# A change to a kernel

A Trainium2 kernel in Tile. Each change is traced through the code before it is run; then its result is given, and at the end why.

## The inputs

From the reference program:

~~~python
D_MODEL = 1024
BATCH = 1
SEQ = 1024
DEPTH = 1
GRID_W = 64
WIN_H_MAX = 8
WIN_W = 16
ATTN_HEADS = 8
ATTN_HEAD_DIM = 64
ATTN_WIDTH = ATTN_HEADS * ATTN_HEAD_DIM
DN_HEADS = 4
DN_HEAD_DIM = 128
DN_WIDTH = DN_HEADS * DN_HEAD_DIM
DN_CONV = 5
DN_CHUNK = 64
D_MIX = ATTN_WIDTH + DN_WIDTH
IN_COLS = 3 * ATTN_WIDTH + 4 * DN_WIDTH + 4 * DN_HEADS
N_GROUPS = 8
EXPERTS_PER_GROUP = 8
N_EXPERTS = N_GROUPS * EXPERTS_PER_GROUP
TOP_K_IN_GROUP = 2
D_EXPERT = D_MODEL // 4
MOE_BLOCK = 256
EPS = 1e-6
kernel_name = 'hybrid_na_gdn_hmoe_block'
_drawn_inputs = setup_inputs
def setup_inputs(seed: int = 0) -> dict:
    key = jax.random.key(seed)
    ks = jax.random.split(key, 24)
    f32 = jnp.float32
    nrm = lambda k, shape, s: jax.random.normal(k, shape, f32) * s
    gain = lambda k, shape: 1.0 + 0.01 * jax.random.normal(k, shape, f32)
    L = DEPTH
    dt = jnp.exp(jax.random.uniform(ks[9], (L, 2, DN_HEADS), f32, np.log(1e-3), np.log(1e-1)))
    return {
        'x': nrm(ks[0], (BATCH, SEQ, D_MODEL), 1.0),
        'ln1_g': gain(ks[1], (L, D_MODEL)),
        'w_in': nrm(ks[2], (L, D_MODEL, IN_COLS), D_MODEL ** -0.5),
        'attn_q_norm_g': gain(ks[3], (L, ATTN_HEAD_DIM)),
        'attn_k_norm_g': gain(ks[4], (L, ATTN_HEAD_DIM)),
        'attn_rpb': nrm(ks[5], (L, ATTN_HEADS, 2 * WIN_H_MAX - 1, 2 * WIN_W - 1), 0.1),
        'attn_out_norm_g': gain(ks[6], (L, ATTN_WIDTH)),
        'dn_conv_w': nrm(ks[7], (L, DN_CONV, 3 * DN_WIDTH), DN_CONV ** -0.5),
        'dn_a_log': jnp.log(jax.random.uniform(ks[8], (L, 2, DN_HEADS), f32, 1.0, 16.0)),
        'dn_dt_bias': dt + jnp.log(-jnp.expm1(-dt)),
        'dn_out_norm_g': gain(ks[10], (L, DN_HEAD_DIM)),
        'w_out': nrm(ks[11], (L, D_MIX, D_MODEL), D_MIX ** -0.5),
        'ln2_g': gain(ks[12], (L, D_MODEL)),
        'router_group_w': nrm(ks[13], (L, D_MODEL, N_GROUPS), D_MODEL ** -0.5),
        'router_group_b': nrm(ks[14], (L, N_GROUPS), 0.01),
        'router_expert_w': nrm(ks[15], (L, D_MODEL, N_EXPERTS), D_MODEL ** -0.5),
        'router_expert_b': nrm(ks[16], (L, N_EXPERTS), 0.01),
        'expert_w_gate': nrm(ks[17], (L, N_EXPERTS, D_MODEL, D_EXPERT), D_MODEL ** -0.5),
        'expert_w_up': nrm(ks[18], (L, N_EXPERTS, D_MODEL, D_EXPERT), D_MODEL ** -0.5),
        'expert_w_down': nrm(ks[19], (L, N_EXPERTS, D_EXPERT, D_MODEL), D_EXPERT ** -0.5),
    }
def setup_inputs(seed=0):
    import zlib
    import numpy as np
    out = dict(_drawn_inputs(seed))
    spreads = {}
    factors = {'ln1_g': 3.419,
     'attn_q_norm_g': 5.32,
     'attn_k_norm_g': 5.974,
     'attn_out_norm_g': 5.575,
     'dn_out_norm_g': 6.419,
     'ln2_g': 4.292,
     'router_group_b': 5.399,
     'router_expert_b': 6.69}
    for name, (base, spread) in spreads.items():
        noise = np.random.default_rng([zlib.crc32(name.encode()), seed]).standard_normal(out[name].shape)
        drawn = base * np.exp(spread * noise) if base else spread * noise
        out[name] = __import__('jax').numpy.asarray(drawn.astype(out[name].dtype))
    for name, factor in factors.items():
        out[name] = (out[name] * factor).astype(out[name].dtype)
    return out
~~~

## The kernel

This version passes the check below. Parts that the changes do not touch are left out, as marked.

~~~python
from contextlib import ExitStack
import concourse.bass as bass
import concourse.tile as tile
from concourse import mybir
from concourse.masks import make_identity
from concourse._compat import with_exitstack
F32 = mybir.dt.float32
F32R = mybir.dt.float32r
I32 = mybir.dt.int32
U32 = mybir.dt.uint32
AF = mybir.ActivationFunctionType
OP = mybir.AluOpType
BF16 = mybir.dt.bfloat16
AX = mybir.AxisListType
PSUM = bass.MemoryType.PSUM
DRAM = bass.MemoryType.DRAM
P = 128
S = 1024
D = 1024
NT = S // P
NK = D // P
AH, AD = 8, 64
DH, DD = 4, 128
CH = 64
NCH = S // CH
EPS = 1e-6
NEG = -1.0e30
CAP = 64
OOB = 65536.0
MW = 12
KC0 = (0, 8, 24, 32)
@with_exitstack
def tile_layer(ctx, tc, a, out, dbg=None):
    nc = tc.nc
    pe, act, dve, pool, sp = nc.tensor, nc.scalar, nc.vector, nc.gpsimd, nc.sync
    def dump(name, t):
        if dbg and name in dbg:
            sp.dma_start(dbg[name], t)
    cst = ctx.enter_context(tc.tile_pool(name="cst", bufs=1))
    dram = ctx.enter_context(tc.tile_pool(name="scr", bufs=1, space=DRAM))
    ident = cst.tile([P, P], F32, name="ident")
    make_identity(nc, ident)
    mhalf = cst.tile([P, 32], F32, name="mhalf")
    pool.memset(mhalf, -0.5)
    def rsqrt(dst, src):
        n = src.shape[1]
        pool.tensor_tensor(dst, src, mhalf[:, :n], op=OP.pow)
    mix = ExitStack()
    psF = mix.enter_context(tc.tile_pool(name="psF", bufs=3, space=PSUM))
    prj = ExitStack()
    hpool = prj.enter_context(tc.tile_pool(name="hpool", bufs=1))
    h_hi = hpool.tile([P, NK, S], F32R, name="h_hi")
    h_lo = hpool.tile([P, NK, S], F32R, name="h_lo")
    lng = ExitStack()
    dnp = lng.enter_context(tc.tile_pool(name="dnp", bufs=1, side="right"))
    qkT = dnp.tile([P, 2, DH, S], F32, name="qkT")
    wpl = prj.enter_context(tc.tile_pool(name="wpl", bufs=2))
    psP = ExitStack()
    psB = psP.enter_context(tc.tile_pool(name="psB", bufs=5, space=PSUM, side="right"))
    def load_split(src, cols):
        hi = wpl.tile([P, NK, 256], F32R, name="w_hi")[:, :, :cols]
        lo = wpl.tile([P, NK, 256], F32R, name="w_lo")[:, :, :cols]
        for k in range(0, NK, 2):
            raw = wpl.tile([P, 2, 256], F32, name="w_raw")[:, :, :cols]
            sp.dma_start(raw, src[:, k:k + 2])
            act.activation(hi[:, k:k + 2], raw, AF.Copy)
            dve.tensor_sub(lo[:, k:k + 2], raw, hi[:, k:k + 2].bitcast(F32))
        return hi, lo
    def mm3(dst, st, mv):
        n = len(st)
        for i in range(n):
            (sh, sl), (mh, ml) = st[i], mv[i]
            pe.matmul(dst, sh, mh, start=(i == 0), stop=False)
            pe.matmul(dst, sh, ml, start=False, stop=False)
            pe.matmul(dst, sl, mh, start=False, stop=(i == n - 1))
    e0 = ExitStack()
    xp = e0.enter_context(tc.tile_pool(name="xp", bufs=8, side="right"))
    xs = e0.enter_context(tc.tile_pool(name="xs", bufs=2, side="right"))
    ln1 = cst.tile([P, NK], F32, name="ln1")
    ss = cst.tile([P, 3, NT], F32, name="ss")
    hn = []
    for t in range(NT):
        xt = xp.tile([P, D], F32, name="xt")
# ... lines 84 to 87 left out
    for t in range(NT):
        xt = hn[t]
        sq = xs.tile([P, D], F32, name="sq")
# ... lines 91 to 97 left out
        if t % 4 == 3:
            t0 = t - 3
            for k in range(NK):
                pt = psB.tile([P, 4, P], F32, name="pB")
# ... lines 102 to 109 left out
    onesm = cst.tile([P, P], F32, name="onesm")
    pool.memset(onesm, 1.0)
    blk = dnp.tile([P, 2, 64], F32, name="blk")
# ... lines 113 to 115 left out
    sel = dnp.tile([P, 2, P], F32, name="sel")
# ... lines 117 to 119 left out
    tri = dnp.tile([P, 2, 64], F32, name="tri")
# ... lines 121 to 125 left out
    i64 = dnp.tile([P, 64], F32, name="i64")
    dve.tensor_copy(i64[0:64, :], ident[0:64, 0:64])
    dve.tensor_copy(i64[64:128, :], ident[64:128, 64:128])
    ag = dnp.tile([P, 2, DH], F32, name="ag")
# ... lines 130 to 132 left out
    convw = dnp.tile([P, 12, 5], F32, name="convw")
    act.dma_start(convw, a["convw"])
    qkg = cst.tile([P, 2], F32, name="qkg")
# ... lines 136 to 138 left out
    cv = dnw.enter_context(tc.tile_pool(name="cv", bufs=2))
    nat = dnw.enter_context(tc.tile_pool(name="nat", bufs=2))
    dabT = cv.tile([64, S], F32, name="acc")
    whi, wlo = load_split(a["w_dab"], 64)
    for n in range(2):
        pd = psF.tile([P, 512], F32, name="pA")
# ... lines 145 to 148 left out
    gt = dnp.tile([P, 10, NCH, DH], F32, name="gt")
    X, T1, T2, BETA, G, GC, EGC, DL, C1, C2 = (gt[:, i] for i in range(10))
    egl = dnp.tile([P, 2, NCH, DH], F32, name="egl")
    nE = dnp.tile([P, NCH, DH], F32, name="nE")
    def gates():
        pg = psB.tile([P, 512], F32, name="pB")
# ... lines 155 to 181 left out
        pc = psB.tile([P, 512], F32, name="pB")
# ... lines 183 to 193 left out
    k_d = dram.tile([S, DH, DD], F32, name="k_d")
    v_d = dram.tile([S, DH, DD], F32, name="v_d")
    SA_d = dram.tile([P, NCH, DH, 2, CH], F32, name="SA_d")
    kq = cst.tile([P, 4, NT, DH], F32, name="kq")
    cq = cst.tile([P, 3, NT, DH], F32, name="cq")
    KSS, QSS, NK1, RK = (kq[:, i] for i in range(4))
    def dn_mm(m, wsp):
        whi, wlo = (v[:, :, (m % 2) * P:(m % 2) * P + P] for v in wsp)
        raw = cv.tile([P, S + 4], F32, name="raw")
        pool.memset(raw[:, 0:2], 0.0)
        pool.memset(raw[:, S + 2:S + 4], 0.0)
        for n in range(2):
            pd = psF.tile([P, 512], F32, name="pA")
            mm3(pd, [(whi[:, k, :], wlo[:, k, :]) for k in range(NK)],
                [(h_hi[:, k, n * 512:(n + 1) * 512], h_lo[:, k, n * 512:(n + 1) * 512]) for k in range(NK)])
            act.activation(raw[:, 2 + n * 512:2 + (n + 1) * 512], pd, AF.Copy)
        return raw
    def dn_conv(m, raw):
        sec, h = divmod(m, 4)
        acc = cv.tile([P, S], F32, name="acc")
        act.activation(acc, raw[:, 0:S], AF.Copy, scale=convw[:, m, 0:1])
        for t in range(1, 5):
            dve.scalar_tensor_tensor(acc, raw[:, t:t + S], convw[:, m, t:t + 1], acc, op0=OP.mult, op1=OP.add)
        dst = qkT[:, sec, h, :] if sec < 2 else acc
        act.activation(dst, acc, AF.Silu)
        return dst
    def dn_turn(m, dst):
        sec, h = divmod(m, 4)
        for t in range(0, NT, 4):
            pt = psB.tile([P, 4, P], F32, name="pB")
            for j in range(4):
                pe.transpose(pt[:, j, :], dst[:, (t + j) * P:(t + j + 1) * P], ident)
            if sec < 2:
                sq = nat.tile([P, 4, P], F32, name="sq")
                act.activation(sq, pt, AF.Square)
                dve.tensor_reduce((KSS, QSS)[sec][:, t:t + 4, h], sq, axis=AX.X, op=OP.add)
            if sec != 1:
                nt = nat.tile([P, 4, P], F32, name="nt")
                if sec == 0:
                    act.activation(nt, pt, AF.Copy)
                else:
                    dve.tensor_tensor(nt, pt, NK1[:, t:t + 4, h, None].to_broadcast([P, 4, P]), op=OP.mult)
                pool.dma_start((k_d, v_d)[sec // 2].rearrange("(t p) h e -> p t h e", p=P)[:, t:t + 4, h], nt)
    dec = ExitStack()
    dcp = dec.enter_context(tc.tile_pool(name="dcp", bufs=1, side="right"))
    dc2 = dec.enter_context(tc.tile_pool(name="dc2", bufs=2, side="right"))
    de = dcp.tile([P, NCH, DH, CH], F32, name="de")
    def decay(n):
        dg = dc2.tile([P, 8, CH], F32, name="dg")
        gcb = GC[:, n:n + 2, :].rearrange("p n h -> p (n h)")[:, :, None].to_broadcast([P, 8, CH])
        pool.tensor_tensor(dg, i64[:, None, :].to_broadcast([P, 8, CH]), gcb, op=OP.mult)
        pr = psB.tile([P, 8, CH], F32, name="pB")
        pe.matmul(pr.rearrange("p a b -> p (a b)"), blk.rearrange("p a b -> p (a b)"),
                  dg.rearrange("p a b -> p (a b)"), start=True, stop=True)
        dve.tensor_tensor(dg, pr, gcb, op=OP.subtract)
        dn = de[:, n:n + 2].rearrange("p n h c -> p (n h) c")
        pool.affine_select(dn[0:64], dg[0:64], pattern=[[0, 8], [1, CH]], compare_op=OP.is_ge, fill=NEG,
# ... lines 251 to 254 left out
    def norms():
# ... lines 256 to 259 left out
        prk = psB.tile([P, 512], F32, name="pB")
# ... lines 261 to 268 left out
    def chunk_mats(n):
        dve.tensor_tensor(de[:, n:n + 2], de[:, n:n + 2], C1[:, n:n + 2, :, None].to_broadcast([P, 2, DH, CH]), op=OP.mult)
        cm = dc2.tile([P, 2, DH, 2, CH], F32, name="cm")
        for j in range(2):
            pG = psB.tile([P, DH, 2, CH], F32, name="pB")
            for hh in range(DH):
                for d in range(2):
                    c0 = step(d, n + j) * CH
                    pe.matmul(pG[d * 64:(d + 1) * 64, hh], qkT[:, 0, hh, c0:c0 + CH], qkT[:, :, hh, c0:c0 + CH],
                              start=True, stop=True)
            dve.tensor_tensor(cm[:, j], pG, de[:, n + j, :, None, :].to_broadcast([P, DH, 2, CH]), op=OP.mult)
        pool.dma_start(SA_d[:, n:n + 2], cm)
    last = None
    for m in range(12):
        if m % 2 == 0:
            wsp = load_split(a["w_dn"][m // 2], 256)
        raw = dn_mm(m, wsp)
        if m == 0:
            gates()
        if last is not None:
            dn_turn(m - 1, last)
        last = dn_conv(m, raw)
        if 1 <= m < 5:
            decay(4 * m - 4)
# ... lines 293 to 306 left out
    npool = prj.enter_context(tc.tile_pool(name="npool", bufs=2, reuse_waits="tile"))
    z_d = dram.tile([S, DH * DD], F32, name="z_d")
    av_d = dram.tile([S, AH * AD], F32, name="av_d")
    q_d = dram.tile([2, P, 2, 2, 2, S // 2], F32, name="q_d")
    kk_d = dram.tile([2, P, 2, 2, S], F32, name="kk_d")
    border = (2, 3, 0, 1, 6, 4, 7, 5)
    def nat_mm(tp, wsp):
        pd = psF.tile([P, 2, 256], F32, name="pA")
        for j in range(2):
            tk = slice((2 * tp + j) * P, (2 * tp + j + 1) * P)
            mm3(pd[:, j], [(h_hi[:, k, tk], h_lo[:, k, tk]) for k in range(NK)],
                [(wsp[0][:, k, :], wsp[1][:, k, :]) for k in range(NK)])
        return pd
    def nat_out(b, tp, pd):
        kind, half = divmod(b, 2)
        ev = npool.tile([P, 2, 256], F32, name="ev")
        act.activation(ev, pd, AF.Copy if kind else AF.Silu)
        dst = (z_d, av_d)[kind][tp * 256:(tp + 1) * 256, half * 256:(half + 1) * 256]
        act.dma_start(dst.rearrange("(j p) c -> p j c", p=P), ev)
    def nat_norm(pd):
        pv = pd.rearrange("p j (h e) -> p (j h) e", e=AD)
        qn = npool.tile([P, 8, AD], F32, name="qn")
        rs = npool.tile([P, 3, 8], F32, name="rsn")
        act.activation(qn, pv, AF.Square)
        dve.tensor_reduce(rs[:, 0], qn, axis=AX.X, op=OP.add)
        dve.tensor_scalar(rs[:, 1], rs[:, 0], 1.0 / AD, EPS, op0=OP.mult, op1=OP.add)
        rsqrt(rs[:, 2], rs[:, 1])
        dve.tensor_tensor(qn, pv, rs[:, 2, :, None].to_broadcast([P, 8, AD]), op=OP.mult)
        return qn
    def nat_turn(b, tp, qn):
        kind, half = divmod(b, 2)
        pt = psF.tile([P, 2, 2, P], F32, name="pA")
        for j in range(2):
            for c in range(2):
                dst = pt[:, c, j]
                if kind == 2:
                    dst = pt[:, c].rearrange("p j t -> p (j t)").rearrange("p (w r x) -> p r w x", w=4, r=4)[:, 2 * j:2 * j + 2]
                pe.transpose(dst, qn[:, j * 4 + c * 2:j * 4 + c * 2 + 2].rearrange("p h e -> p (h e)"), ident)
        gain = qkg[:, kind - 2:kind - 1]
        pf = pt.rearrange("p c j t -> p c (j t)")
        ev = npool.tile([P, 2, 2, 256], F32, name="ev2")
        act.activation(ev[:, 0].bitcast(F32R), pf, AF.Copy, scale=gain)
        dve.scalar_tensor_tensor(ev[:, 1], pf, gain, ev[:, 0], op0=OP.mult, op1=OP.subtract)
        if kind == 3:
            pool.dma_start(kk_d[half].rearrange("p i c t -> p (i c) t")[:, :, tp * 256:(tp + 1) * 256],
                           ev.rearrange("p i c t -> p (i c) t"))
        else:
            dst = q_d[half, :, tp // 2].rearrange("p i c (w y) -> p (i c w) y", w=4)
            pool.dma_start(dst[:, :, tp % 2 * 64:tp % 2 * 64 + 64], ev.rearrange("p i c (w y) -> p (i c w) y", w=4))
    ws = {b: load_split(a["w_nat"][b], 256) for b in border[:2]}
    scn = ExitStack()
    X_d = dram.tile([2, P, 2, 32, 32], F32, name="X_d")
    T_d = dram.tile([P, NCH, DH, CH], F32, name="T_d")
    NH = NCH * DH
    Sv = SA_d.rearrange("(d b r) n h s (e c) -> s d b e (n h) r c", d=2, b=2, e=2)[0]
    inv = ExitStack()
    cbp = inv.enter_context(tc.tile_pool(name="cbp", bufs=1, side="right"))
    cb = cbp.tile([P, NH, 32], F32, name="cb")
    pool.dma_start(cb[0:32], Sv[0, 0, 1].rearrange("m r c -> r m c"))
    pool.dma_start(cb[96:128], Sv[1, 1, 0].rearrange("m r c -> r m c"))
    with tc.tile_pool(name="sy", bufs=1, side="right") as sy:
        sa = sy.tile([P, 2, 32, 32], F32, name="sa")
        sf = sy.tile([P, 2, 32, 32], F32, name="sf")
        xt = sy.tile([P, 2, 32, 32], F32, name="xt")
        tmp = sy.tile([P, 512], F32, name="tmp")
        for b in range(2):
            pool.dma_start(sf[0:64, b], Sv[0, b, b])
            pool.dma_start(sa[64:128, b], Sv[1, b, b])
        act.activation(sa[0:64], sf[0:64].rearrange("p b j i -> p b i j"), AF.Copy)
        pool.memset(xt, 0.0)
        pool.memset(xt.rearrange("p b c r -> p b (c r)")[:, :, 0:1024:33], 1.0)
        for j in range(31):
            shape = [P, 2, j + 1, 31 - j]
            tv = tmp[:, :2 * (j + 1) * (31 - j)].rearrange("p (b c i) -> p b c i", b=2, c=j + 1)
            dve.tensor_tensor(tv, sa[:, :, None, j + 1:32, j].to_broadcast(shape),
                              xt[:, :, 0:j + 1, j:j + 1].to_broadcast(shape), op=OP.mult)
            xv = xt[:, :, 0:j + 1, j + 1:32]
            dve.tensor_tensor(xv, xv, tv, op=OP.subtract)
        act.activation(sf, xt.rearrange("p b c r -> p b r c"), AF.Copy)
        pool.dma_start(X_d[0], xt)
        act.dma_start(X_d[1], sf)
    with tc.tile_pool(name="ty", bufs=1, side="right") as ty:
        TT = ty.tile([P, NH, CH], F32, name="TT")
        XdT = ty.tile([P, NH, 32], F32, name="XdT")
        wt = ty.tile([P, NH, 32], F32, name="wt")
        pool.memset(TT[32:64, :, 0:32], 0.0)
        pool.memset(TT[64:96, :, 32:64], 0.0)
        for m0, m1 in ((0, 16), (16, 64)):
            for d in range(2):
                for b in range(2):
                    p0 = d * 64 + b * 32
                    pool.dma_start(TT[p0:p0 + 32, m0:m1, b * 32:b * 32 + 32],
                                   X_d[d, d * 64 + m0:d * 64 + m1, b].rearrange("m p q -> p m q"))
                    sp.dma_start(XdT[p0:p0 + 32, m0:m1], X_d[1 - d, d * 64 + m0:d * 64 + m1, b].rearrange("m p q -> p m q"))
        for g in range(4):
            ms = range(g * 16, g * 16 + 16)
            gs = slice(g * 16, g * 16 + 16)
            pw = psB.tile([P, 16, 32], F32, name="pB")
            for m in ms:
                pe.matmul(pw[32:64, m % 16], cb[0:32, m], XdT[0:32, m], start=True, stop=True)
                pe.matmul(pw[64:96, m % 16], cb[96:128, m], XdT[96:128, m], start=True, stop=True)
            act.activation(wt[32:64, gs], pw[32:64], AF.Copy)
            dve.tensor_copy(wt[64:96, gs], pw[64:96])
            px = psB.tile([P, 16, 32], F32, name="pB")
            for m in ms:
# ... lines 412 to 418 left out
    on_d = dram.tile([2, S, DH * DD], F32, name="on_d")
    sc1 = scn.enter_context(tc.tile_pool(name="sc1", bufs=1, side="right"))
    sc2 = scn.enter_context(tc.tile_pool(name="sc2", bufs=2, side="right"))
    psK = scn.enter_context(tc.tile_pool(name="psK", bufs=1, space=PSUM, side="right"))
    hf = [slice(d * 64, d * 64 + 64) for d in range(2)]
    atb = [sc1.tile([P, 2, DH, 2, CH], F32, name=f"at{i}") for i in range(2)]
    wb = [sc1.tile([P, DH, 2, DD], F32, name=f"w{i}") for i in range(2)]
# ... lines 426 to 429 left out
    for n in range(NCH):
        ch = [slice(step(d, n) * CH, step(d, n) * CH + CH) for d in range(2)]
        kn = sc2.tile([P, DH, DD], F32, name="kn")
        vn = sc2.tile([P, DH, DD], F32, name="vn")
        at, w = atb[n % 2], wb[n % 2]
# ... lines 435 to 440 left out
        kd = sc2.tile([P, DH, DD], F32, name="kd")
# ... lines 442 to 444 left out
        else:
            r = sc2.tile([P, DH, DD], F32, name="r")
            pk = psK.tile([P, DH, DD], F32, name="pk")
# ... lines 448 to 451 left out
        pw = psK.tile([P, DH, DD], F32, name="pw")
# ... lines 453 to 457 left out
        if n < NCH - 1:
            sn = sc2.tile([P, DH, 2, DD], F32, name="sn")
            for g in range(0, DH, 2):
                ps = psK.tile([P, 2, 2, DD], F32, name=f"ps{g}")
# ... lines 462 to 470 left out
        o = sc2.tile([P, DH, DD], F32, name="o")
        if n > 0:
            po = psK.tile([P, DH, DD], F32, name="po")
# ... lines 474 to 477 left out
        po = psK.tile([P, DH, DD], F32, name="po")
# ... lines 479 to 504 left out
    a1 = e4.enter_context(tc.tile_pool(name="a1", bufs=1, side="right", reuse_waits="tile"))
    a2 = e4.enter_context(tc.tile_pool(name="a2", bufs=2, side="right", reuse_waits="tile"))
    psQ = mix.enter_context(tc.tile_pool(name="psQ", bufs=2, space=PSUM, side="right", reuse_waits="tile"))
    aTs = [a1.tile([P, AH // 2, S // 2], F32, name="aT")]
    vw = a1.tile([P, 4, 4, AH * AD], F32, name="vw")
    for w in range(4):
        for r in range(4):
            src = av_d.rearrange("(g r c) f -> r c g f", g=4, r=4)[r, KC0[w]:KC0[w] + 32]
            sp.dma_start(vw[r * 32:(r + 1) * 32, w], src)
    blocks = [(half, pr, w, h) for half in range(2) for pr in range(AH // 2) for w in range(4) for h in range(2)]
    qks, lgs, bts, pvs, pTs = {}, {}, {}, {}, {}
    def load_qk(half, pr):
        q2 = a2.tile([P, 2, 512], F32R, name="q2")
        k2 = a2.tile([P, 2, 768], F32R, name="k2")
        kl = a2.tile([64, 2, 768], F32R, name="kl")
        heads = lambda v: v.rearrange("(h e) t -> e h t", h=2)
        ks = slice(half * 256, half * 256 + 768)
        for u in range(2):
            pool.dma_start(q2[u * 64:(u + 1) * 64], heads(q_d[pr // 2, :, half, u, pr % 2]))
            pool.dma_start(k2[u * 64:(u + 1) * 64], heads(kk_d[pr // 2, :, 0, pr % 2, ks]))
        pool.dma_start(kl, heads(kk_d[pr // 2, :, 1, pr % 2, ks]))
        qks[half, pr] = q2, k2, kl
    def attn_logits(i):
        half, pr, w, h = blocks[i]
        if w == 0 and h == 0:
            if i == 0:
# ... lines 531 to 533 left out
        if h == 0:
            bts[i // 2] = a2.tile([P, 2, 384], F32, name="bt")
            sp.dma_start(bts[i // 2], a["bias"][pr, w * 2 + half])
        q2, k2, kl = qks[half, pr]
        kv = lambda t: t.rearrange("p (r c) -> p r c", c=64)[:, :, KC0[w]:KC0[w] + 32]
        pq = psQ.tile([P, 384], F32, name="pq")
# ... lines 540 to 542 left out
        mx = a2.tile([P, 4], F32, name="mx", bufs=4)
        lg = lgs[i] = a2.tile([P, 384], F32, name="lg", bufs=4)
# ... lines 545 to 549 left out
    def attn_turn(i):
        lg = lgs.pop(i)
        pt = psQ.tile([P, 4, P], F32, name="pt")
        for g in range(3):
            pe.transpose(pt[:, g], lg[:, g * P:(g + 1) * P], ident)
        pTs[i] = a2.tile([P, 3, P], F32, name="pT")
        act.activation(pTs[i], pt[:, 0:3], AF.Copy)
    def attn_values(i):
        half, pr, w, h = blocks[i]
        if h == 0:
            pvs[i // 2] = psQ.tile([P, P], F32, name="pv", bufs=1)
        pv, pT, hc = pvs[i // 2], pTs.pop(i), (pr * 2 + h) * AD
        for g in range(3):
            pe.matmul(pv[h * 64:h * 64 + 64], vw[:, w, half + g, hc:hc + AD], pT[:, g], start=(g == 0), stop=(g == 2))
        if h == 1:
            av = aTs[half][:, pr].rearrange("p (r c) -> p r c", c=64)[:, :, w * 16:w * 16 + 16]
            return dve.tensor_copy(av, pv.rearrange("p (r c) -> p r c", c=16))
    for i in range(3):
# ... lines 568 to 570 left out
    atp = mix.enter_context(tc.tile_pool(name="atp", bufs=1, reuse_waits="tile"))
    aTs.append(atp.tile([P, AH // 2, S // 2], F32, name="aT"))
    rc = mix.enter_context(tc.tile_pool(name="rc", bufs=1, reuse_waits="tile"))
    o2 = mix.enter_context(tc.tile_pool(name="o2", bufs=2, reuse_waits="tile"))
    wop = mix.enter_context(tc.tile_pool(name="wop", bufs=1, reuse_waits="tile"))
    dng = rc.tile([P, 1], F32, name="dng")
    sp.dma_start(dng, a["dng"])
    aog = rc.tile([P, AH // 2], F32, name="aog")
    sp.dma_start(aog, a["aog"])
    def load_wo(half):
        hi = wop.tile([P, 4, D], F32R, name="wo_hi")
        lo = wop.tile([P, 4, D], F32R, name="wo_lo")
        for k in range(4):
            for n in range(0, D, 512):
                raw = wop.tile([P, 512], F32, name="wo_raw", bufs=2)
                sp.dma_start(raw, a["w_out"][:, half * 4 + k, n:n + 512])
                if half:
                    act.activation(hi[:, k, n:n + 512], raw, AF.Copy)
                    dve.tensor_sub(lo[:, k, n:n + 512], raw, hi[:, k, n:n + 512].bitcast(F32))
                else:
                    act.activation(hi[:, k, n:n + 512], raw, AF.Copy, scale=aog[:, k:k + 1])
                    dve.scalar_tensor_tensor(lo[:, k, n:n + 512], raw, aog[:, k:k + 1], hi[:, k, n:n + 512].bitcast(F32),
                                             op0=OP.mult, op1=OP.subtract)
        return hi, lo
    xd_d = dram.tile([S, D], F32, name="xd_d")
    dns = {}
    def dn_pre(t):
        tk = slice(t * P, (t + 1) * P)
        zt = o2.tile([P, DH, DD], F32, name="zt")
        sp.dma_start(zt.rearrange("p h e -> p (h e)"), z_d[tk])
        ot = o2.tile([P, DH, DD], F32, name="ot")
        ob = o2.tile([P, DH, DD], F32, name="ob")
        sp.dma_start(ot.rearrange("p h e -> p (h e)"), on_d[0, tk])
        sp.dma_start(ob.rearrange("p h e -> p (h e)"), on_d[1, tk])
        x2 = o2.tile([P, D], F32, name="x2", bufs=5)
        sp.dma_start(x2, a["x"][tk, :])
        dve.tensor_tensor(ot, ot, ob, op=OP.add)
        act.activation(ob, ot, AF.Square)
        ms = o2.tile([P, 3, DH], F32, name="ms")
        dve.tensor_reduce(ms[:, 0], ob, axis=AX.X, op=OP.add)
# ... lines 611 to 614 left out
        for h in range(DH):
            dve.scalar_tensor_tensor(ot[:, h], ot[:, h], ms[:, 2, h:h + 1], zt[:, h], op0=OP.mult, op1=OP.mult)
        dns[t] = ot, x2
    def dn_turn2(t):
        ot, x2 = dns[t]
        pt = psF.tile([P, DH, P], F32, name="pA")
        for h in range(DH):
            pe.transpose(pt[:, h], ot[:, h], ident)
        d_hi = o2.tile([P, DH, P], F32R, name="t_hi")
        d_lo = o2.tile([P, DH, P], F32R, name="t_lo")
        act.activation(d_hi, pt, AF.Copy, scale=dng)
        dve.scalar_tensor_tensor(d_lo, pt, dng, d_hi.bitcast(F32), op0=OP.mult, op1=OP.subtract)
        dns[t] = d_hi, d_lo, x2
    def dn_mm2(t):
        d_hi, d_lo, x2 = dns.pop(t)
        for n in range(2):
            pw = psF.tile([P, 512], F32, name="pA")
            cs = slice(n * 512, (n + 1) * 512)
            mm3(pw, [(d_hi[:, k], d_lo[:, k]) for k in range(4)], [(wo[0][:, k, cs], wo[1][:, k, cs]) for k in range(4)])
            dve.tensor_tensor(x2[:, cs], pw, x2[:, cs], op=OP.add)
        pool.dma_start(xd_d[t * P:(t + 1) * P], x2)
    tbl = dram.tile([64 * S, 4], I32, name="tbl")
    tblv = tbl.rearrange("(b p r) w -> b p r w", p=P, r=32)
    ln2 = rc.tile([P, 2, NK], F32, name="ln2")
    wr = rc.tile([P, NK, 72], F32, name="wr")
    br = rc.tile([P, 72], F32, name="br")
    iot = rc.tile([P, 64], F32, name="iot")
    tokc = rc.tile([P, NT], F32, name="tokc")
    before = rc.tile([P, P], BF16, name="before")
    onesb = rc.tile([P, P], BF16, name="onesb")
    oh = rc.tile([P, NT, 64], BF16, name="oh")
    x2_d = dram.tile([S, D], F32, name="x2_d")
    fa = rc.tile([P, 2, NT], F32, name="fa")
    def router_consts():
        pad = rc.tile([P, 32, 4], I32, name="pad")
# ... lines 650 to 654 left out
        sp.dma_start(wr, a["w_r"])
        dve.tensor_tensor(wr, wr, ln2[:, 0, :, None].to_broadcast([P, NK, 72]), op=OP.mult)
        sp.dma_start(br, a["b_r"].to_broadcast([P, 72]))
        pool.iota(iot, pattern=[[1, 64]], base=0, channel_multiplier=0, allow_small_or_imprecise_dtypes=True)
        pool.iota(tokc, pattern=[[P, NT]], base=0, channel_multiplier=1, allow_small_or_imprecise_dtypes=True)
        pool.memset(onesb, 1.0)
        pool.affine_select(before, onesb, pattern=[[1, P]], compare_op=OP.is_gt, fill=0.0, base=0, channel_multiplier=-1)
    aos, rts, placed = {}, {}, []
    def ao_pre(t):
        aT = aTs[t // 4][:, :, t % 4 * P:t % 4 * P + P]
        x2 = o2.tile([P, D], F32, name="x2", bufs=5)
        sp.dma_start(x2, xd_d[t * P:(t + 1) * P])
        sq = o2.tile([P, AH // 2, P], F32, name="zt")
        act.activation(sq, aT, AF.Square)
        a_hi = o2.tile([P, AH // 2, P], F32R, name="t_hi")
        a_lo = o2.tile([P, AH // 2, P], F32R, name="t_lo")
        act.activation(a_hi, aT, AF.Copy)
        dve.tensor_sub(a_lo, aT, a_hi.bitcast(F32))
        aos[t] = x2, sq, a_hi, a_lo
    def ao_mm(t):
        x2, sq, a_hi, a_lo = aos[t]
        tk = slice(t * P, (t + 1) * P)
        psa = psQ.tile([P, 384], F32, name="pq")
        for pr in range(AH // 2):
            pe.matmul(psa[:, 0:1], sq[:, pr], onesm[:, 0:1], start=(pr == 0), stop=(pr == 3))
        dve.tensor_scalar(fa[:, 0, t:t + 1], psa[:, 0:1], 1.0 / (AH * AD), EPS, op0=OP.mult, op1=OP.add)
        rsqrt(fa[:, 1, t:t + 1], fa[:, 0, t:t + 1])
        for n in range(2):
            pw = psF.tile([P, 512], F32, name="pA")
# ... lines 684 to 689 left out
    def router_turn(t):
        x2 = aos.pop(t)[0]
        rt = o2.tile([P, 64], F32, name="rt")
        xT = o2.tile([P, NK, P], F32, name="xTr")
        act.activation(xT.rearrange("p k t -> p (k t)"), x2, AF.Square, accum_out=rt[:, 0:1])
        dve.tensor_scalar(rt[:, 1:2], rt[:, 0:1], 1.0 / D, EPS, op0=OP.mult, op1=OP.add)
        rsqrt(rt[:, 2:3], rt[:, 1:2])
        for g in range(2):
            pt = psQ.tile([P, 4, P], F32, name="pt")
            for k in range(4):
                pe.transpose(pt[:, k], x2[:, (g * 4 + k) * P:(g * 4 + k + 1) * P], ident)
            if g == 0:
                act.activation(xT[:, g * 4:g * 4 + 4], pt, AF.Copy)
            else:
                dve.tensor_copy(xT[:, g * 4:g * 4 + 4], pt)
        rts[t] = rt, xT
    def router_pick(t):
        rt, xT = rts[t]
        pl = psQ.tile([P, 384], F32, name="pq")
        for k in range(NK):
            pe.matmul(pl[:, :72], xT[:, k], wr[:, k], start=(k == 0), stop=(k == NK - 1))
        lg = o2.tile([P, 72], F32, name="rlg")
        dve.scalar_tensor_tensor(lg, pl[:, :72], rt[:, 2:3], br, op0=OP.mult, op1=OP.add)
        mi = o2.tile([P, 2, 8], U32, name="mi")
        mf = o2.tile([P, 2, 8], F32, name="mf")
# ... lines 715 to 721 left out
        ig = o2.tile([P, 8, 8], F32, name="ig")
        dve.tensor_tensor(ig, lg[:, 8:72].rearrange("p (g j) -> p j g", g=8), rt[:, None, 24:32].to_broadcast([P, 8, 8]), op=OP.mult)
        dve.tensor_reduce(rt[:, 32:40], ig, axis=AX.X, op=OP.add)
        dve.max(rt[:, 40:48], rt[:, 32:40])
        dve.max_index(mi[:, 1], rt[:, 40:48], rt[:, 32:40])
        dve.tensor_copy(mf[:, 1], mi[:, 1])
        gk = o2.tile([P, 3, 2], F32, name="gk")
        GATE, EID, RNK = (gk[:, i] for i in range(3))
        dve.scalar_tensor_tensor(EID, gs.to_broadcast([P, 2]), 8.0, mf[:, 1, 0:2], op0=OP.mult, op1=OP.add)
        o64 = o2.tile([P, 2, 64], F32, name="o64")
        for c in range(2):
            dve.tensor_scalar(o64[:, c], iot, EID[:, c:c + 1], None, op0=OP.is_equal)
        dve.tensor_tensor(oh[:, t], o64[:, 0], o64[:, 1], op=OP.add)
        act.activation(rt[:, 5:6], rt[:, 40:41], AF.Exp, scale=-1.0, bias=rt[:, 41:42])
        dve.scalar_tensor_tensor(rt[:, 6:7], rt[:, 5:6], 1.0, rt[:, 4:5], op0=OP.add, op1=OP.mult)
        dve.reciprocal(GATE[:, 0:1], rt[:, 6:7])
        dve.tensor_tensor(GATE[:, 1:2], GATE[:, 0:1], rt[:, 5:6], op=OP.mult)
        row = o2.tile([P, 2, 4], I32, name="row", bufs=NT)
        rf = row.bitcast(F32)
        dve.tensor_copy(row[:, :, 0:2], tokc[:, t:t + 1, None].to_broadcast([P, 2, 2]))
        dve.tensor_copy(rf[:, :, 2], GATE)
        dve.tensor_copy(rf[:, :, 3], rt[:, 2:3].to_broadcast([P, 2]))
        rts[t] = o64, EID, RNK, row
    def router_rank(t):
        o64, EID, RNK, row = rts.pop(t)
        pn = psQ.tile([P, P], F32, name="pv", bufs=1)
# ... lines 748 to 752 left out
        slot = o2.tile([P, 2], I32, name="slot", bufs=NT)
        dve.scalar_tensor_tensor(slot, EID, float(S), RNK, op0=OP.mult, op1=OP.add)
        for c in range(2):
            ins = pool.indirect_dma_start(out=tbl, out_offset=bass.IndirectOffsetOnAxis(ap=slot[:, c:c + 1], axis=0),
                                          in_=row[:, c], in_offset=None)
            for i in placed:
                tc.declare_no_dep(ins.ins, i.ins, reason="every token and expert has its own slot")
            placed.append(ins)
    stages = ((ao_pre, 1), (ao_mm, 0), (router_turn, -1), (router_pick, -2), (router_rank, -3))
    tail = [(f, i + o) for i in range(-1, NT + 3) for f, o in stages if 0 <= i + o < NT]
# ... lines 763 to 786 left out
    mwA = ctx.enter_context(tc.tile_pool(name="mwA", bufs=4, side="right", reuse_waits="tile"))
    def load_w(mw, e, eng=sp, after=None, how=mybir.DependencyClass.Sync, w=None, parts=(0, 1, 2)):
        if w is None:
            w = mw.tile([P, 3, 2048], F32, name="we")
        for i in parts:
            ins = eng.dma_start(w[:, i], a[("w_gate", "w_up", "w_down")[i]][e].rearrange("(p k) f -> p (k f)", p=P))
            if after is not None:
                tc.add_manual_dep(ins.ins, after.ins.name, mybir.DependencyInfo(how, mybir.DependencyReason.DATA),
                                  reason="more urgent transfers first")
        return w
    steps = [(gp, gp * 8 + j) for j in range(8) for gp in range(4)]
    wt = {}
    pace = [steps[i // 2][1] + 32 * (i % 2) for i in range(4)]
    for f, t in [(None, 0)] + tail:
        ins = f(t) if f else last
        if f is None or f is ao_mm and 4 <= t < 7:
            e = pace.pop(0)
            wt.setdefault(e % 32, []).append(load_w(mwA, e, after=ins))
    cnt = rc.tile([1, 64], F32, name="cnt")
    lim = rc.tile([1, 14], F32, name="lim")
    over = o2.tile([P, D], F32, name="x2", bufs=5)[0:1, :64 * 14].rearrange("p (e i) -> p e i", i=14)
    ci = cst.tile([1, 128], I32, name="ci")
    pn = psQ.tile([P, P], F32, name="pv", bufs=1)
# ... lines 810 to 812 left out
    dve.tensor_tensor(ci[:, 0:32], cnt[:, 0:32], cnt[:, 32:64], op=OP.max)
    pool.iota(lim, pattern=[[CAP, 14]], base=2 * CAP, channel_multiplier=0, allow_small_or_imprecise_dtypes=True)
    dve.tensor_tensor(over, cnt[:, :, None].to_broadcast([1, 64, 14]), lim[:, None, :].to_broadcast([1, 64, 14]), op=OP.is_gt)
    dve.tensor_reduce(cnt, over, axis=AX.X, op=OP.add)
    dve.tensor_copy(ci[:, 64:128], cnt)
    dve.tensor_reduce(lim[:, 0:1], cnt, axis=AX.X, op=OP.add)
    dve.tensor_copy(ci[:, 32:33], lim[:, 0:1])
    mix.close()
    m1 = ctx.enter_context(tc.tile_pool(name="m1", bufs=1, reuse_waits="tile"))
    m2 = ctx.enter_context(tc.tile_pool(name="m2", bufs=2, reuse_waits="tile"))
    mwB = ctx.enter_context(tc.tile_pool(name="mwB", bufs=2, reuse_waits="tile"))
    psX = ctx.enter_context(tc.tile_pool(name="psX", bufs=2, space=PSUM, reuse_waits="tile"))
    ln2p = m1.tile([P, NK], F32, name="ln2p")
    act.dma_start(ln2p, a["ln2"][:, 1])
    tS = [m1.tile([P, 32, 4], I32, name=f"tS{i}") for i in range(2)]
    tv = tbl.rearrange("(d e r) w -> d r e w", d=2, r=S)
    for tl in range(2):
        for d in range(2):
            (act, sp)[d].dma_start(tS[tl][d * 64:(d + 1) * 64], tv[d, tl * CAP:(tl + 1) * CAP])
    LA = 3
    xgb = [m1.tile([P, D], F32, name=f"xg{i}") for i in range(LA + 1)]
    xg2 = [m1.tile([P, D], F32, name=f"xh{i}") for i in range(2)]
    for x in xgb + xg2:
        dve.memset(x, 0.0)
    rows = {gp: [] for gp in range(4)}
    def gather(xg, meta, n):
        return pool.indirect_dma_start(out=xg[:n], out_offset=None, in_=x2_d, in_offset=bass.IndirectOffsetOnAxis(ap=meta[:n, 0:1], axis=0),
                                bounds_check=S - 1, oob_is_err=False)
    def turn(xg, n):
        xT = m2.tile([P, NK, P], F32, name="xT", bufs=3)
        for g in range(2):
            pt = psX.tile([P, 4, P], F32, name="pt")
            for k in range(4):
                pe.transpose(pt[:, k, :n], xg[:n, g * 4 + k:D:NK], ident[:n, :n])
            dve.tensor_tensor(xT[:, g * 4:g * 4 + 4, :n], pt[:, :, :n],
                              ln2p[:, g * 4:g * 4 + 4, None].to_broadcast([P, 4, n]), op=OP.mult)
        return xT
    def experts(ws, meta, xT, gp, between=None):
        n = CAP * len(ws)
        mf = meta.bitcast(F32)
        pp = psX.tile([P, 2, 256], F32, name="pp")
        order = [(k, d) for k in range(NK) for d in range(len(ws))]
        if between is None:
            order.sort(key=lambda kd: kd[1])
        for k, d in order:
            pe.matmul(pp[d * CAP:(d + 1) * CAP], xT[:, k, d * CAP:(d + 1) * CAP],
                      ws[d][:, 0:2, k * 256:(k + 1) * 256], start=(k == 0), stop=(k == NK - 1))
        if between:
            between()
        sg = m2.tile([P, 256], F32, name="sg")
        act.activation(sg[:n], pp[:n, 0], AF.Silu, scale=mf[:n, 3:4])
        dve.scalar_tensor_tensor(sg[:n], pp[:n, 1], mf[:n, 3:4], sg[:n], op0=OP.mult, op1=OP.mult)
        ph = psX.tile([P, 2, P], F32, name="ph", bufs=1)
        for k in range(2):
            pe.transpose(ph[:, k, :n], sg[:n, k:256:2], ident[:n, :n])
        hT = m2.tile([P, 2, P], F32, name="hT")
        act.activation(hT[:, :, :n], ph[:, :, :n], AF.Copy)
        yg = m2.tile([P, D], F32, name="yg", bufs=3)
        for c in range(2):
            cs = slice(c * 512, (c + 1) * 512)
            po = psX.tile([P, 512], F32, name="po")
            for k in range(2):
                for d, w in enumerate(ws):
                    pe.matmul(po[d * CAP:(d + 1) * CAP], hT[:, k, d * CAP:(d + 1) * CAP],
                              w[:, 2, k * D + c * 512:k * D + (c + 1) * 512], start=(k == 0), stop=(k == 1))
            dve.tensor_scalar(yg[:n, cs], po[:n], mf[:n, 2:3], None, op0=OP.mult)
        ins = pool.indirect_dma_start(out=out, out_offset=bass.IndirectOffsetOnAxis(ap=meta[:n, 0:1], axis=0), in_=yg[:n],
                                      in_offset=None, bounds_check=S - 1, oob_is_err=False, compute_op=OP.add)
        if gp is None:
            return
        for g, ii in rows.items():
            if g != gp:
                for i in ii:
                    tc.declare_no_dep(ins.ins, i.ins, reason="rows of the tokens of other groups")
        rows[gp].append(ins)
    NS = len(steps)
    more, xTs = {}, {}
    def second(i):
        e = steps[i][1]
        more[i] = nc.values_load(ci[:, e:e + 1], min_val=0, max_val=S)
        with tc.If(more[i] > CAP):
            gather(xg2[i % 2], tS[1][:, e], P)
    for i in range(LA):
        ins = gather(xgb[i], tS[0][:, steps[i][1]], P)
    xTs[0] = turn(xgb[0], P)
    second(0)
    for i in range(NS):
        gp, e = steps[i]
        if i + 2 < NS:
            f = steps[i + 2][1]
            mw = mwB if i % 3 == 0 else mwA
            args = (pool, ins, mybir.DependencyClass.NoSync) if i == 0 else ()
            if i + 2 < NS - 1:
                wt[f] = (load_w(mw, f, *args), load_w(mw, f + 32, *args))
            else:
                wt[f] = [load_w(mw, f + 32 * d, parts=(0, 1)) for d in range(2)]
                for d in range(2):
                    load_w(mw, f + 32 * d, w=wt[f][d], parts=(2,))
        if i + LA < NS:
            gather(xgb[(i + LA) % (LA + 1)], tS[0][:, steps[i + LA][1]], P)
        def ahead():
            if i + 1 < NS:
                xTs[i + 1] = turn(xgb[(i + 1) % (LA + 1)], P)
        experts(wt[e], tS[0][:, e], xTs[i], gp, ahead if i + 1 < NS else None)
        if i + 1 < NS:
            second(i + 1)
        with tc.If(more[i] > CAP):
            experts(wt[e], tS[1][:, e], turn(xg2[i % 2], P), gp, list)
    rest = nc.values_load(ci[:, 32:33], min_val=0, max_val=S)
    with tc.If(rest > 0):
        with tc.For_i(0, 64) as e:
            left = nc.values_load(ci[:, bass.ds(e + 64, 1)], min_val=0, max_val=14)
            with tc.For_i(0, left) as i:
                w = load_w(mwA, e)
                meta = m2.tile([P, 4], I32, name="meta")
                sp.dma_start(meta[:CAP], tbl[bass.ds(e * S + i * CAP + 2 * CAP, CAP)])
                gather(xg2[0], meta, CAP)
                experts([w], meta, turn(xg2[0], CAP), None)
def layout(inputs):
    import numpy as np
    g = {k: np.asarray(v) for k, v in inputs.items()}
    a = {}
    col = lambda v, n: np.ascontiguousarray(v.reshape(n, P).T)
    a["x"] = g["x"][0]
    a["ln1"] = col(g["ln1_g"][0], NK)
    w = g["w_in"][0]
    wk = lambda cols: w[:, cols].reshape(NK, P, -1).transpose(1, 0, 2)
    dq = 3 * AH * AD
    order = [dq + s * 512 + h * P for s in (1, 0, 2) for h in range(4)]
    a["w_dn"] = np.stack([np.concatenate([wk(slice(c, c + P)) for c in order[i:i + 2]], 2) for i in range(0, 12, 2)])
    cw = g["dn_conv_w"][0]
    a["convw"] = np.ascontiguousarray(np.stack([cw[:, c - dq:c - dq + P].T for c in order], 1))
    dab0 = 3584
    wd = np.zeros((P, NK, 64), np.float32)
    for d in range(2):
        for ab in range(2):
            wd[:, :, d * 32 + ab * 4:d * 32 + ab * 4 + 4] = wk(slice(dab0 + ab * 8 + d * 4, dab0 + ab * 8 + d * 4 + 4))
    a["w_dab"] = wd
    a["w_nat"] = np.stack([wk(slice(c, c + 256)) for c in (3072, 3328, 1024, 1280, 0, 256, 512, 768)])
    a["qkg"] = np.stack([np.tile(g[k][0], 2) for k in ("attn_q_norm_g", "attn_k_norm_g")], 1)
    a["aog"] = col(g["attn_out_norm_g"][0], 4)
    a["dng"] = g["dn_out_norm_g"][0][:, None]
    l2 = g["ln2_g"][0]
    a["ln2"] = np.stack([col(l2, NK), l2.reshape(P, NK)], 1)
    a["w_r"] = np.concatenate([g["router_group_w"][0], g["router_expert_w"][0]], 1).reshape(NK, P, 72).transpose(1, 0, 2)
    a["b_r"] = np.concatenate([g["router_group_b"][0], g["router_expert_b"][0]])[None]
    a["w_gate"], a["w_up"], a["w_down"] = (g[f"expert_w_{n}"][0] for n in ("gate", "up", "down"))
    a["w_out"] = g["w_out"][0].reshape(NK, P, D).transpose(1, 0, 2)
    rpb = g["attn_rpb"][0]
    bias = np.full((AH // 2, 8, P, 2, 384), NEG, np.float32)
    qr, qc = np.divmod(np.arange(P), 16)
    kr, kc = np.divmod(np.arange(384), 32)
    for w in range(4):
        for half in range(2):
            r, c = (half * 8 + qr)[:, None], (w * 16 + qc)[:, None]
            rr, cc = (half * 4 + kr)[None], (KC0[w] + kc)[None]
            r0, c0 = np.clip(r - 4, 0, 8), np.clip(c - 8, 0, 48)
            ok = (rr >= r0) & (rr < r0 + 8) & (cc >= c0) & (cc < c0 + 16)
            qi, ki = np.nonzero(ok)
            for h in range(AH):
                bias[h // 2, w * 2 + half, qi, h % 2, ki] = rpb[h, (rr - r + 7)[qi, ki], (cc - c + 15)[qi, ki]]
    a["bias"] = bias
    a["a_log"], a["dt_bias"] = g["dn_a_log"][0], g["dn_dt_bias"][0]
    return {k: np.ascontiguousarray(v) for k, v in a.items()}
def kernel(**inputs):
    import concourse.bacc as bacc
    from concourse.bass_utils import run_bass_kernel_spmd
    arrays = layout(inputs)
    nc = bacc.Bacc("TRN2", target_bir_lowering=False, num_devices=1)
    args = {k: nc.dram_tensor(f"in_{k}", v.shape, mybir.dt.from_np(v.dtype), kind="ExternalInput").ap()
            for k, v in arrays.items()}
    out = nc.dram_tensor("out", (S, D), F32, kind="ExternalOutput").ap()
    with tile.TileContext(nc) as tc:
        tile_layer(tc, args, out)
    r = run_bass_kernel_spmd(nc, [{f"in_{k}": v for k, v in arrays.items()}], core_ids=[0])
    return r.results[0]["out"].reshape(1, S, D)
~~~

## The check

Each version is built for the chip and then run in the instruction-level simulator with its race detector on. The run must end, and the outputs must be finite and agree with the reference within bounds. A version can fail by a data race, a semaphore race, a deadlock, NaN or inf, wrong values, a read of memory that it has not written, or a refusal by the build. The simulator fills memory that was never written with NaN and refuses most reads of bytes that still belong to an earlier tile. Tile gives a tile its slot at its first write; tiles of one tag take their slots in the order in which the code first writes them, while other ready work may be reordered; a deadlock over slots is found when the kernel is built. The race detector takes semaphore waits and drains, with what follows from them, as order. Queue order serves between TensorE's matmuls and transposes, except in the row-tile case below; on another engine it does not order a compute instruction's write after an earlier compute instruction's read, whatever the distance. It also counts as data races, when nothing orders them, two engines on one PSUM bank and 32-partition quadrant, reads included; two matmuls from different row tiles of one tiling mode into one bank and quadrant; and two Pool instructions in which different Q7 cores both read or both write the same 16 partitions, the cores being counted from each operand's start partition. A wait on an engine's compute instruction covers its earlier compute instructions. Most reads of SBUF or PSUM bytes last written under another tensor's name are refused, padding included.

## Change 1, to the kernel above

~~~diff
--- before.py
+++ after.py
@@ -820,7 +820,7 @@
     mix.close()
     m1 = ctx.enter_context(tc.tile_pool(name="m1", bufs=1, reuse_waits="tile"))
     m2 = ctx.enter_context(tc.tile_pool(name="m2", bufs=2, reuse_waits="tile"))
-    mwB = ctx.enter_context(tc.tile_pool(name="mwB", bufs=2, reuse_waits="tile"))
+    mwB = ctx.enter_context(tc.tile_pool(name="mwB", bufs=3, reuse_waits="tile"))
     psX = ctx.enter_context(tc.tile_pool(name="psX", bufs=2, space=PSUM, reuse_waits="tile"))
     ln2p = m1.tile([P, NK], F32, name="ln2p")
     act.dma_start(ln2p, a["ln2"][:, 1])
@@ -829,17 +829,17 @@
     for tl in range(2):
         for d in range(2):
             (act, sp)[d].dma_start(tS[tl][d * 64:(d + 1) * 64], tv[d, tl * CAP:(tl + 1) * CAP])
-    LA = 3
+    LA = 2
     xgb = [m1.tile([P, D], F32, name=f"xg{i}") for i in range(LA + 1)]
-    xg2 = [m1.tile([P, D], F32, name=f"xh{i}") for i in range(2)]
-    for x in xgb + xg2:
+    xg2 = m1.tile([P, D], F32, name="xg2")
+    for x in xgb + [xg2]:
         dve.memset(x, 0.0)
     rows = {gp: [] for gp in range(4)}
     def gather(xg, meta, n):
         return pool.indirect_dma_start(out=xg[:n], out_offset=None, in_=x2_d, in_offset=bass.IndirectOffsetOnAxis(ap=meta[:n, 0:1], axis=0),
                                 bounds_check=S - 1, oob_is_err=False)
     def turn(xg, n):
-        xT = m2.tile([P, NK, P], F32, name="xT", bufs=3)
+        xT = m2.tile([P, NK, P], F32, name="xT")
         for g in range(2):
             pt = psX.tile([P, 4, P], F32, name="pt")
             for k in range(4):
@@ -867,7 +867,7 @@
             pe.transpose(ph[:, k, :n], sg[:n, k:256:2], ident[:n, :n])
         hT = m2.tile([P, 2, P], F32, name="hT")
         act.activation(hT[:, :, :n], ph[:, :, :n], AF.Copy)
-        yg = m2.tile([P, D], F32, name="yg", bufs=3)
+        yg = m2.tile([P, D], F32, name="yg")
         for c in range(2):
             cs = slice(c * 512, (c + 1) * 512)
             po = psX.tile([P, 512], F32, name="po")
@@ -891,21 +891,19 @@
         e = steps[i][1]
         more[i] = nc.values_load(ci[:, e:e + 1], min_val=0, max_val=S)
         with tc.If(more[i] > CAP):
-            gather(xg2[i % 2], tS[1][:, e], P)
+            gather(xg2, tS[1][:, e], P)
     for i in range(LA):
         ins = gather(xgb[i], tS[0][:, steps[i][1]], P)
     xTs[0] = turn(xgb[0], P)
     second(0)
     for i in range(NS):
         gp, e = steps[i]
-        if i + 2 < NS:
-            f = steps[i + 2][1]
-            mw = mwB if i % 3 == 0 else mwA
+        for n in range(4 if i == 0 else 2 * i + 5, min(2 * i + 7, 2 * NS)):
+            f = steps[n // 2][1]
+            mw = mwA if n % 7 < 4 else mwB
             args = (pool, ins, mybir.DependencyClass.NoSync) if i == 0 else ()
-            if i + 2 < NS - 1:
-                wt[f] = (load_w(mw, f, *args), load_w(mw, f + 32, *args))
-            else:
-                wt[f] = [load_w(mw, f + 32 * d, parts=(0, 1)) for d in range(2)]
+            wt.setdefault(f, []).append(load_w(mw, f + n % 2 * 32, *args, parts=(0, 1, 2) if n < 2 * NS - 2 else (0, 1)))
+            if n == 2 * NS - 1:
                 for d in range(2):
                     load_w(mw, f + 32 * d, w=wt[f][d], parts=(2,))
         if i + LA < NS:
@@ -914,10 +912,10 @@
             if i + 1 < NS:
                 xTs[i + 1] = turn(xgb[(i + 1) % (LA + 1)], P)
         experts(wt[e], tS[0][:, e], xTs[i], gp, ahead if i + 1 < NS else None)
+        with tc.If(more[i] > CAP):
+            experts(wt[e], tS[1][:, e], turn(xg2, P), gp, list)
         if i + 1 < NS:
             second(i + 1)
-        with tc.If(more[i] > CAP):
-            experts(wt[e], tS[1][:, e], turn(xg2[i % 2], P), gp, list)
     rest = nc.values_load(ci[:, 32:33], min_val=0, max_val=S)
     with tc.If(rest > 0):
         with tc.For_i(0, 64) as e:
@@ -926,8 +924,8 @@
                 w = load_w(mwA, e)
                 meta = m2.tile([P, 4], I32, name="meta")
                 sp.dma_start(meta[:CAP], tbl[bass.ds(e * S + i * CAP + 2 * CAP, CAP)])
-                gather(xg2[0], meta, CAP)
-                experts([w], meta, turn(xg2[0], CAP), None)
+                gather(xg2, meta, CAP)
+                experts([w], meta, turn(xg2, CAP), None)
 def layout(inputs):
     import numpy as np
     g = {k: np.asarray(v) for k, v in inputs.items()}
~~~

### Trace

1. Hunks in diff order.
- `mwB`: `bufs=2` becomes 3, tag `we`, [P,3,2048] F32.
- `LA = 2`: `xgb` shrinks from four tiles to three. `xg2` becomes one tile, memset with the others.
- `xT` and `yg` lose `bufs=3` and take the pool's 2.
- `second` gathers into the single `xg2`.
- Weight loads are numbered by `n`, two per step, with pool chosen by `n % 7 < 4`. The split of the last pair keys on `2 * NS - 2`.
- The overflow `If` with `experts` moves ahead of `second(i + 1)`.
- The spill loop uses `xg2`.

2. Space. One `we` slot is 3*2048*4 = 24576 bytes per partition, so growth is 24576 less four removed 4096-byte tiles, which is 8192 net. The pools open at the end can be added.
- mwA: 4*24576 = 98304. mwB: 3*24576 = 73728.
- m1: `ln2p` 32, `tS` 2*512 = 1024, `xgb` 12288, `xg2` 4096; together 17440.
- m2: `xT` 8192, `sg` 2048, `hT` 2048, `yg` 8192, `meta` 2*32 padded = 64; together 20544.
- cst in printed lines: ident 512, mhalf 128, ln1 32, ss 96, onesm 512, qkg 32 padded, kq 512, cq 384, ci 512; together 2720.

The total is 98304+73728+17440+20544+2720 = 212736. The Trainium skill's SBUF page gives 224 KiB active less 16 KiB of descriptor scratch, which is about 208 KiB, or about 212,800 bytes. The printed tiles fit with under 100 bytes left. A further cst tile in an omitted line could change that, but none is printed, so the refusal stays only a possibility.

3. Does `mix.close()` free the left side before mwB opens? `atp`, `rc`, `o2`, `wop` and `psF` all enter `mix`, and the new pools open after the close. mwA is entered on `ctx` with `side="right"`, as before. PSUM in `psX` is pt 2, pp 2, ph 1, po 2: seven banks, untouched.

4. Weight numbering. `pace` gives [0, 32, 8, 40], so loads 0..3 sit in mwA as `wt[0]` and `wt[8]`, each ordered (e, e+32).
- i=0: `range(4, 7)` gives n=4,5,6; all have n%7 in 4..6, so they take the three mwB slots. n=4 and 5 are experts 16 and 48; n=6 is expert 24.
- i=1: `range(7, 9)`, n%7 = 0 and 1, mwA, over loads 0 and 1. n=7 appends expert 56 to `wt[24]`.
- i=2: n=9,10 go to mwA over loads 2 and 3. i=3: n=11,12 go to mwB over 4 and 5.
- i=4: n=13 takes mwB over 6, n=14 takes mwA over 7.

In general step i loads 2i+5 and 2i+6 over 2i-2 and 2i-1, the pair of step i-1.

5. Can such a load wait on a reader that comes later in the code? The readers of pair i-1 are `experts(wt[e], tS[0]...)` and the overflow `experts`, both traced in trip i-1, ahead of the loads in trip i. The third mwB slot is what lets n=6 be written in trip 0 with no release at all. No slot cycle forms.

6. Does each step have its weights? Step i needs 2i and 2i+1, while trip i has loaded through 2i+6. At i=15 it needs 30 and 31 and has 36.

At the end: i=28 loads 61 and 62; i=29 has `range(63, 64)`; i=30 and 31 have empty ranges. n=62 and 63 load parts (0, 1), and at n=63 both part 2 loads run on `wt[f][0]` and `wt[f][1]` with f = `steps[31][1]` = 31. Every part of both tiles is written before `experts(31)` reads `w[:, 2, ...]`. That also settles unwritten reads.

7. The `args` of trip 0: `load_w(mw, f, pool, ins, NoSync, parts=...)` binds positionally to `eng`, `after`, `how`, with `parts` as keyword, so no duplicate argument. `ins` is now the gather into `xgb[1]`, a Pool instruction ahead of the Pool loads; this edge without sync between two instructions of one queue points backwards and closes no cycle by itself. The data order of the mwB bytes against the old mix tiles comes from Tile's own release waits, not from this edge.

8. Gather ring of three. Before the loop, `xgb[0]` and `xgb[1]` are filled and `turn(xgb[0])` runs.
- i=0 gathers step 2 into `xgb[2]`; `ahead` turns `xgb[1]`.
- i=1 gathers step 3 into `xgb[0]`, whose reader was the turn of step 0, already traced; `ahead` turns `xgb[2]`.
- i=15 gathers step 17 into `xgb[2]`, last read for step 14 in trip 13.
- i=29 gathers step 31 into `xgb[1]`; i=30 turns `xgb[(31) % 3]` = `xgb[1]`.

Indices agree. Rows skipped by the bounds check hold zeros or older rows of the same tile, since `for x in xgb + [xg2]` writes all partitions, so no NaN and no foreign name.

9. The single `xg2`: would the gather for step i+1 overwrite rows that overflow step i still needs? The diff moves `with tc.If(more[i] > CAP): experts(... turn(xg2, P) ...)` ahead of `second(i + 1)`. So the sequence is gather(i), turn(i), gather(i+1), and Tile's tracking on one tile supplies the write-after-read wait. Where `more[i]` is at most CAP, neither block reads. `more[i]` is loaded by `second(i)` in trip i-1, or ahead of the loop for 0, before its use. The values are right.

10. `xT` with two slots. First writes run xTs[0], xTs[1], overflow 0, xTs[2], overflow 1.
- xTs[1] is written by `between()` in `experts(0)` into the second slot.
- Overflow 0 needs a free slot: xTs[0] has its last reader in the `pp` matmuls of `experts(0)`, traced earlier, so it goes.
- xTs[2] is written in `experts(1)` after the matmuls that read xTs[1]; overflow 0's tile is already done.

At trip 31 there is no `ahead`, and the overflow tile follows the matmuls of xTs[31]. At no time must three live at once.

11. `yg` with two slots: its last reader is the scatter `in_=yg[:n]`. The third `yg` waits for the first scatter's completion. Among the earlier scatters it depends for data only on those of its own group, because `declare_no_dep` lifts those of other groups. The scatter sequence per group (main, then overflow, then four steps on) is unaltered by moving `second`, so accumulates on shared rows stay ordered. The lifted pairs touch tokens whose chosen group differs, hence other rows of `out`.

12. The spill loop: `load_w(mwA, e)` takes an mwA slot after n=63, whose readers are all in trip 31. `gather(xg2, meta, CAP)`, `turn(xg2, CAP)` and `experts([w], ...)` use 64 partitions of the memset tile. `turn` gets one `xT` per body, within two slots.

13. Names: the loop variable `n` shadows nothing live, as `gather`, `turn` and `experts` have their own `n`. `wt.setdefault(f, [])` meets only list entries. No tuple remains to append to.

14. Weighing. No order, index or slot fault appears. The riskiest new access is the reuse of `xg2` by `second(i + 1)`, closed by the overflow `If` now standing before it. What remains is the narrow space margin of under 100 bytes, dependent on omitted cst tiles; the sum of the printed ones fits. The forecast is that the version builds and agrees with the reference.

Verdict before the run: it passes the check (chance of passing: 82 in 100).

### Result

The version deadlocked.

~~~text
DeadlockException: Deadlock detected!
Tile we_8615 (needed by I-8616, InstDMACopy from kernel.py::792) is waiting for a slot of tag 'we' (without tag= or offset=, a tile's tag is its name) of pool 'mwA' (bufs=4); all of that tag's slots are held by we_7649, we_7811, we_7929, we_8048.
Tile xg2_8431 (needed by I-8435, InstMemset from kernel.py::836) is waiting for a slot of tag 'xg2' (without tag= or offset=, a tile's tag is its name) of pool 'm1' (bufs=1); all of that tag's slots are held by xg2_8430.
Tile we_8891 (needed by I-8892, InstDMACopy from kernel.py::792) is waiting for a slot of tag 'we' (without tag= or offset=, a tile's tag is its name) of pool 'mwB' (bufs=3); all of that tag's slots are held by we_8473, we_8477, we_8481.
If the tiles on a line above must be live at the same time, raise bufs= for their tag or give some of them another tag.
  line 983, in kernel: with tile.TileContext(nc) as tc:
~~~

## Trying a fix

The second line of the message names the fault: an InstMemset needs `xg2_8431`, but the one slot of tag `xg2` in `m1` is held by `xg2_8430`. With `LA = 2`, the comprehension `name=f"xg{i}"` names its three tiles xg0, xg1 and xg2. The added line `xg2 = m1.tile([P, D], F32, name="xg2")` gives the overflow tile the same name, hence the same tag. The memset loop writes `xgb[2]` first. That tile is still gathered into and turned in the step loop, and it cannot release its slot before the separate overflow tile is written, so `second(0)` and the work behind it stall. The `mwA` and `mwB` lines are weight loads waiting for tiles whose `experts` never run. A repair has to give the overflow tile its own tag; raising `bufs` would also double the slots of every `m1` tag.

~~~diff
--- before.py
+++ after.py
@@ -832,5 +832,5 @@
     LA = 2
     xgb = [m1.tile([P, D], F32, name=f"xg{i}") for i in range(LA + 1)]
-    xg2 = m1.tile([P, D], F32, name="xg2")
+    xg2 = m1.tile([P, D], F32, name="xh")
     for x in xgb + [xg2]:
         dve.memset(x, 0.0)
~~~

The tag `xh` occurs nowhere else in `m1`, so both memsets get a slot and the weight slots can be released as the steps finish. The failing build gave the two tiles one slot; the rename adds 4096 bytes per partition. The printed tiles then total 212736 of about 212,800, leaving under 100, so a left-out `cst` tile could cause a refusal. The gather ring and the `n % 7` rotation close when recounted, so space is the main risk. Chance of passing: 85 in 100.

The patched version passed the check.

The pass confirms that a tag of its own for the overflow tile ends the deadlock and that the pools fit with both tiles; the patched version was not run on a chip. The patch cures the fault and gives up no part of the change. The try's "raising `bufs` would also double the slots of every `m1` tag" holds for the pool's `bufs` only: a tile call can raise its own tag, as `bufs=5` on `x2` does. So "A repair has to give the overflow tile its own tag" is too strict: two slots for the tag `xg2` alone would also keep the two tiles apart.

## Why change 1 failed

The rule comes from the message: without `tag=` or `offset=`, "a tile's tag is its name", and tiles of one tag share its `bufs` slots. `m1` has `bufs=1`, so two tiles of one name must not be live together, and here `xgb[2]` is still gathered into in trip 27 and turned in trip 28. The kernel before the change named its overflow tiles `xh{i}`, which met no `xg{i}`.

On a chip. The build stops while the instructions are being ordered, so no program exists and nothing reaches a chip.

The trace in hindsight. No step compared tile names. Step 2 listed "`xgb` 12288, `xg2` 4096" as four slots, assuming that each `m1.tile` call gets its own. Expanding `name=f"xg{i}"` for i = 0, 1, 2 beside `name="xg2"` would have shown the clash. Step 13, on names, looked only at Python names such as `n` and `wt`.

Further closings fall with it. Step 5's "No slot cycle forms" checked only the readers of the weights, not what the overflow `experts` waits for. Step 8 took the memset of all four tiles as done, and step 9 treated `xg2` as a tile with a slot of its own. Step 10's "so it goes" for overflow 0 checked only the `xT` slot, though that turn reads the tile that is never placed. Step 14's "No order, index or slot fault appears" rests on these and is false as well.

For the failing version step 2's sum is too high: with one shared slot `m1` holds 13344, so the printed total is 208640, the margin about 4,200 and the growth 4096. In the patched version step 2's sum of the printed tiles holds, 212736, with under 100 left. Left-out lines may hold further `cst` tiles, so the real margin is not shown, but the build accepted the version. The weight numbering in steps 4 and 6 and the ring indices in step 8 recount correctly.

To carry over. When a change adds or renames a tile or alters the range behind a formatted name, expand every name in that pool and look for a repeat. In a pool with `bufs=1`, a repeated name puts two long-lived tiles on one slot, unless a `tag=`, `offset=` or `bufs=` at the tile call keeps them apart.
